# A change to a kernel

A Trainium2 kernel in Tile. Each change is traced through the code before it is run; then its result is given, and at the end why.

## The inputs

From the reference program:

~~~python
D_MODEL = 1024
BATCH = 1
SEQ = 512
DEPTH = 2
D_MIX = D_MODEL
CONV_DIM = D_MIX // 2
CONV_GROUPS = 8
CONV_WIDTH = 31
GLA_HEADS = 4
GLA_VAL_DIM = D_MIX // 2
GLA_HEAD_V = GLA_VAL_DIM // GLA_HEADS
GLA_KEY_DIM = GLA_VAL_DIM // 2
GLA_HEAD_K = GLA_KEY_DIM // GLA_HEADS
GATE_RANK = 16
GATE_TAU = 16.0
GLA_CHUNK = 64
IN_COLS = 2 * CONV_DIM + 2 * GLA_KEY_DIM + 2 * GLA_VAL_DIM + GATE_RANK
MEM_LEN = 256
X_HEADS = 4
X_HEAD_DIM = D_MODEL // X_HEADS
D_FF = int(math.ceil(8 * D_MODEL / 3 / 256) * 256)
DEEPNORM_ALPHA = (2 * DEPTH) ** 0.25
DEEPNORM_BETA = (8 * DEPTH) ** -0.25
LN_EPS = 1e-5
kernel_name = "hybrid_conv_gla_deepnorm_trunk"
_drawn_inputs = setup_inputs
def setup_inputs(seed: int = 0) -> dict:
    key = jax.random.key(seed)
    ks = jax.random.split(key, 24)
    nrm = lambda k, shape, scale: jax.random.normal(k, shape, jnp.float32) * scale
    gain = lambda k, shape: 1.0 + nrm(k, shape, 0.02)
    L = DEPTH
    return {
        "x": nrm(ks[0], (BATCH, SEQ, D_MODEL), 1.0),
        "mem": nrm(ks[1], (BATCH, MEM_LEN, D_MODEL), 1.0),
        "ln0_g": gain(ks[2], (D_MODEL,)),
        "ln0_b": nrm(ks[3], (D_MODEL,), 0.02),
        "w_in": nrm(ks[4], (L, D_MODEL, IN_COLS), D_MODEL ** -0.5),
        "w_a2": nrm(ks[5], (L, GATE_RANK, GLA_KEY_DIM), GATE_RANK ** -0.5),
        "b_a": nrm(ks[6], (L, GLA_KEY_DIM), 0.01),
        "conv_w": nrm(ks[7], (L, CONV_WIDTH, CONV_DIM), CONV_WIDTH ** -0.5),
        "conv_b": nrm(ks[8], (L, CONV_DIM), 0.02),
        "conv_ln_g": gain(ks[9], (L, CONV_DIM)),
        "conv_ln_b": nrm(ks[10], (L, CONV_DIM), 0.02),
        "gla_norm_g": gain(ks[11], (L, GLA_HEAD_V)),
        "w_mix_out": nrm(ks[12], (L, D_MIX, D_MODEL), DEEPNORM_BETA * D_MIX ** -0.5),
        "ln1_g": gain(ks[13], (L, D_MODEL)),
        "ln1_b": nrm(ks[14], (L, D_MODEL), 0.02),
        "w_xq": nrm(ks[15], (L, D_MODEL, D_MODEL), D_MODEL ** -0.5),
        "w_xkv": jnp.concatenate([
            nrm(ks[16], (L, D_MODEL, D_MODEL), D_MODEL ** -0.5),
            nrm(jax.random.fold_in(ks[16], 1), (L, D_MODEL, D_MODEL), DEEPNORM_BETA * D_MODEL ** -0.5)], axis=-1),
        "w_xo": nrm(ks[17], (L, D_MODEL, D_MODEL), DEEPNORM_BETA * D_MODEL ** -0.5),
        "ln2_g": gain(ks[18], (L, D_MODEL)),
        "ln2_b": nrm(ks[19], (L, D_MODEL), 0.02),
        "w_ffn_in": nrm(ks[20], (L, D_MODEL, 2 * D_FF), D_MODEL ** -0.5),
        "w_ffn_out": nrm(ks[21], (L, D_FF, D_MODEL), DEEPNORM_BETA * D_FF ** -0.5),
        "ln3_g": gain(ks[22], (L, D_MODEL)),
        "ln3_b": nrm(ks[23], (L, D_MODEL), 0.02),
    }
def setup_inputs(seed=0):
    import zlib
    import numpy as np
    out = dict(_drawn_inputs(seed))
    spreads = {}
    factors = {'b_a': 8.0, 'conv_b': 6.678, 'conv_ln_g': 24.45, 'conv_ln_b': 24.628, 'gla_norm_g': 21.96}
    for name, (base, spread) in spreads.items():
        noise = np.random.default_rng([zlib.crc32(name.encode()), seed]).standard_normal(out[name].shape)
        drawn = base * np.exp(spread * noise) if base else spread * noise
        out[name] = __import__('jax').numpy.asarray(drawn.astype(out[name].dtype))
    for name, factor in factors.items():
        out[name] = (out[name] * factor).astype(out[name].dtype)
    return out
~~~

## The kernel

This version passes the check below. Parts that the changes do not touch are left out, as marked.

~~~python
from contextlib import ExitStack, nullcontext
import numpy as np
import concourse.bacc as _bacc
import concourse.bass as bass
import concourse.tile as _tile
from concourse import mybir
from concourse._compat import with_exitstack
from concourse.bass_utils import run_bass_kernel_spmd
from concourse.masks import make_identity
F32 = mybir.dt.float32
F32R = mybir.dt.float32r
I32 = mybir.dt.int32
U8 = mybir.dt.uint8
AF = mybir.ActivationFunctionType
ALU = mybir.AluOpType
AX = mybir.AxisListType
P = 128
T = 512
D = 1024
L = 2
NT = T // P
NK = D // P
CD = 512
CW = 31
DFF = 2816
MEM = 256
CH = 64
RANK = 16
NCH = T // CH
XH = 4
ALPHA = (2 * L) ** 0.25
EPS = 1e-5
TAU = 16.0
QSCALE = 0.125
XSCALE = 1.0 / 16.0
RING = 4
NBLK = 15
RAW = 4
TMP = 4
EVB = 6
HP = 1500
NR = CW + 5
VS = (256.0 / 3.0) ** 2
BANKS = {"acc": 4, "tr": 2, "cv": 2}
@with_exitstack
def trunk(ctx: ExitStack, tc, a, out):
    nc = tc.nc
    PE, ACT, DVE, POOL = nc.tensor, nc.scalar, nc.vector, nc.gpsimd
    const = ctx.enter_context(tc.tile_pool(name="const", bufs=1))
    lay = ctx.enter_context(tc.tile_pool(name="lay", bufs=1))
    small = ctx.enter_context(tc.tile_pool(name="small", bufs=4))
    tmp = ctx.enter_context(tc.tile_pool(name="tmp", bufs=TMP))
    evp = ctx.enter_context(tc.tile_pool(name="evp", bufs=EVB))
    stage = ctx.enter_context(tc.tile_pool(name="stage", bufs=RAW))
    quad = ctx.enter_context(tc.tile_pool(name="quad", bufs=4))
    ring = ctx.enter_context(tc.tile_pool(name="ring", bufs=RING))
    blk = ctx.enter_context(tc.tile_pool(name="blk", bufs=NBLK))
    dram = ctx.enter_context(tc.tile_pool(name="dram", bufs=1, space=bass.MemoryType.DRAM))
    psum = ctx.enter_context(tc.tile_pool(name="psum", bufs=2, space=bass.MemoryType.PSUM))
    def f(ap):
        return ap.bitcast(F32)
    def bank(name, tag="acc"):
        return psum.tile([P, 512], F32, tag=tag, name=name, bufs=BANKS[tag])
    def block(shape, dt, name):
        return blk.tile(shape, dt, tag="b", name=name)
    def quarter(shape, name):
        return quad.tile(shape, F32, tag="s", name=name)
    ident = const.tile([P, P], F32, name="ident")
    make_identity(nc, ident)
    causal = const.tile([P, CH], U8, name="causal")
    causal_f = tmp.tile([P, T], F32, tag="t", name="causal_f")[:, :CH]
# ... lines 72 to 78 left out
    reset = const.tile([P, T], F32, name="reset")
    DVE.memset(reset, 1.0)
    DVE.memset(reset[:, 0::CH], 0.0)
    junk = const.tile([P, D], U8, name="junk")
    spin_ps = psum.tile([P, 512], F32, tag="cv", name="spin", bufs=BANKS["cv"])
    def spin(n):
        for _ in range(n):
            PE.matmul(spin_ps[:, :P], reset[:, :P], reset[:, :P], start=True, stop=True)
    spin(10)
    h = [const.tile([P, D], F32, name=f"h{i}") for i in range(NT)]
    def split(hi, lo, src, eng=DVE):
        ins = ACT.activation(hi, src, AF.Copy)
        eng.tensor_sub(lo, src, f(hi))
        return ins
    wlo = [[POOL, DVE], 0]
    def wlo_engines(*engs):
        wlo[0], wlo[1] = engs, 0
    def wlo_next():
        e = wlo[0][wlo[1] % len(wlo[0])]
        wlo[1] += 1
        return e
    def new_hT(name):
        return [[block([P, 4, T], F32R, f"hT{j}{i}_{name}") for i in range(2)] for j in range(2)]
    def mov_hT(hT):
        return lambda kt: (hT[0][kt // 4][:, kt % 4, :], hT[1][kt // 4][:, kt % 4, :])
    aside = []
    behind_act = []
    lo_end = [None]
    def behind(load):
        if aside:
            with tc.issue_after(load.ins):
                aside.pop(0)()
    def wchunk(src, nk, ncol, name, resident=False, fine=False, after=None):
        raw = stage.tile([P, 1024], F32, tag="raw", name=f"raw_{name}")
        rv = raw.rearrange("p (k c) -> p k c", k=nk)
        sv = src.rearrange("(k p) c -> p k c", p=P)
        if fine:
            for k in range(nk):
                nc.sync.dma_start(rv[:, k, :], sv[:, k, :])
        else:
            behind(nc.sync.dma_start(rv, sv))
        if resident:
            w = block([P, 2, 1024], F32R, f"w_{name}")
        else:
            w = ring.tile([P, 2, 1024], F32R, tag="w", name=f"w_{name}")
        eng, step = wlo_next(), 512 if fine else 1024
        for c0 in range(0, 1024, step):
            s = slice(c0, c0 + step)
            hold = behind_act.pop(0) if behind_act else None
            with tc.issue_after(hold.ins) if hold is not None else nullcontext():
                ACT.activation(w[:, 0, s], raw[:, s], AF.Copy)
            with tc.issue_after(after.ins) if after is not None else nullcontext():
                lo_end[0] = eng.tensor_sub(w[:, 1, s], raw[:, s], f(w[:, 0, s]))
        return (
            w[:, 0, :].rearrange("p (k c) -> p k c", k=nk),
            w[:, 1, :].rearrange("p (k c) -> p k c", k=nk),
        )
    def mm3(o, lh, ll, rh, rl, start, stop):
        PE.matmul(o, lh, rh, start=start, stop=False)
        PE.matmul(o, lh, rl, start=False, stop=False)
        return PE.matmul(o, ll, rh, start=False, stop=stop)
    def rstd_of(v, n, name):
        y = small.tile([P, n], F32, tag=f"ny{n}", name=f"y_{name}")
        t = small.tile([P, n], F32, tag=f"nt{n}", name=f"t_{name}")
        s = small.tile([P, n], F32, tag=f"ns{n}", name=f"s_{name}")
        DVE.tensor_scalar(y.bitcast(I32), v.bitcast(I32), -0.5, 1597463007.0 - 2.0 ** 31, ALU.mult, ALU.add)
        def vyy():
            if n > 1:
                DVE.tensor_mul(t, y, v)
                DVE.tensor_mul(t, t, y)
            else:
                DVE.tensor_scalar(t, y, v, y, ALU.mult, ALU.mult)
        def step(o, x, c, z):
            if n > 1:
                DVE.scalar_tensor_tensor(o, x, c, z, ALU.add, ALU.mult)
            else:
                DVE.tensor_scalar(o, x, c, z, ALU.add, ALU.mult)
        vyy()
        step(y, t, -3.0, y)
        vyy()
        step(s, t, -40.0 / 3.0, t)
        step(y, s, 80.0, y)
        return y
    def bcast_row(dst, src_row, n, q):
        q.dma_start(dst, src_row.unsqueeze(0).to_broadcast([P, n]))
    def load_gb(g, b, name, q=nc.sync):
        gb = block([P, 2, D], F32, f"gb_{name}")
        bcast_row(gb[:, 0, :], g, D, q)
        bcast_row(gb[:, 1, :], b, D, q)
        return gb
    def ln_stats(tt, name, n=2):
        return small.tile([P, n, 6], F32, tag=f"st{n}", name=f"st_{name}{tt}")
    def layer_norm(tt, sums, gb, name, hT=None, store=None):
        ht = h[tt]
        nm = small.tile([P, 1], F32, tag="nm", name=f"nm_{name}{tt}")
        v = small.tile([P, 1], F32, tag="v", name=f"v_{name}{tt}")
# ... lines 175 to 178 left out
        else:
            mv = small.tile([P, 2], F32, tag="mv", name=f"mv_{name}{tt}")
# ... lines 181 to 188 left out
        for i in range(2):
            for c0 in range(i * 512, (i + 1) * 512, 256 if tail else 512):
                s = slice(c0, c0 + (256 if tail else 512))
                DVE.scalar_tensor_tensor(ht[:, s], ht[:, s], y, gb[:, 1, s], ALU.mult, ALU.add)
                if store is not None:
                    (nc.scalar if c0 % 512 else nc.sync).dma_start(store[:, s], ht[:, s])
            if hT is None:
                continue
            pt = bank(f"lt_{name}{tt}_{i}", tag="tr")
# ... lines 198 to 203 left out
                continue
            ts_ = slice(tt * P, (tt + 1) * P)
            split(hT[0][i][:, :, ts_], hT[1][i][:, :, ts_], pv)
    def proj_feat(w, mov, specs, name, n=T, halves=False):
        work = []
        for si, (c0, ncol, evac) in enumerate(specs):
            kk = 1024 // ncol
            wcs = [wchunk(w[ci * kk * P:(ci + 1) * kk * P, c0:c0 + ncol], kk, ncol, f"{name}{si}{ci}")
                   for ci in range(NK // kk)]
            banks = [bank(f"pp_{name}{si}{m}") for m in range(ncol // P)]
            work.append((kk, wcs, banks, evac))
        parts = [(0, n // 2), (n // 2, n)] if halves else [(0, n)]
        for t0, t1 in parts:
            for kk, wcs, banks, evac in work:
                for ci, (wh, wl) in enumerate(wcs):
                    for m, bk in enumerate(banks):
                        ms = slice(m * P, (m + 1) * P)
                        for k in range(kk):
                            kt = ci * kk + k
                            mh, ml = mov(kt)
                            mm3(bk[:, t0:t1], wh[:, k, ms], wl[:, k, ms], mh[:, t0:t1],
                                ml[:, t0:t1], kt == 0, kt == NK - 1)
                if t1 == n:
                    with tc.high_priority(offset=HP):
                        for m, bk in enumerate(banks):
                            evac(m, bk[:, :n])
    def proj_tok(w, mov, c0, evac, name, groups=((0, 1), (2, 3)), after=None, pause=False):
        wcs = []
        def chunk(ci):
            wcs.append(wchunk(w[ci * 2 * P:(ci + 1) * 2 * P, c0:c0 + 512], 2, 512, f"{name}{ci}",
                              after=after if ci else None))
        for ci in range(3 if pause else 4):
            chunk(ci)
        for grp in groups:
            banks = {tt: bank(f"pt_{name}_{tt}") for tt in grp}
            for ci in range(4):
                if pause and ci == 3:
                    yield
                    chunk(3)
                    yield
                wh, wl = wcs[ci]
                for tt in grp:
                    tsl = slice(tt * P, (tt + 1) * P)
                    for k in range(2):
                        kt = ci * 2 + k
                        mh, ml = mov(kt)
                        mm3(banks[tt], mh[:, tsl], ml[:, tsl], wh[:, k, :], wl[:, k, :],
                            kt == 0, kt == NK - 1)
            with tc.high_priority(offset=HP):
                for tt in grp:
                    evac(tt, banks[tt])
            yield
    def run(gen):
        for _ in gen:
            pass
    def out_chunk(w, k, name, resident, after=None):
        return wchunk(w[k * P:(k + 1) * P, :], 1, D, f"{name}{k}", resident=resident, after=after)
    def out_proj(w, stat, name, scale, norm=None, fin=False, wcs=()):
        nk = len(stat)
        wcs = list(wcs)
        wcs += [out_chunk(w, k, name, k >= RING) for k in range(len(wcs), nk)]
        for tt in range(NT):
# ... lines 266 to 277 left out
            if norm is not None:
                st = ln_stats(tt, name, D // sw) if last else \
                    small.tile([P, 2], F32, tag="sums", name=f"sums_{name}{tt}")
# ... lines 281 to 288 left out
    def add_into(dst, src):
        POOL.dma_start(dst, src, accum_op=ALU.add, max_dma_last_dim=4096)
    class Quads:
        def __init__(self, name):
            self.name = name
            self.b = {(i, t): block([P, 2, 4, 256], F32R, f"B{i}{t}_{name}") for t in range(2) for i in range(2)}
            self.raw = {n: quarter([P, 4, 256], f"q{n}_{name}") for n in ("11", "21", "12")}
            self.d = {n: block([P, 2, 4, 256], F32R, f"{n}_{name}") for n in ("T3", "T1", "T2", "T4")}
            self.late = []
        def split_t(self, n, src, s, neg=False):
            hi, lo = self.d[n][:, 0, :, s], self.d[n][:, 1, :, s]
            if neg:
                ACT.activation(hi, src, AF.Copy, scale=-1.0)
                DVE.scalar_tensor_tensor(lo, src, -1.0, f(hi), ALU.mult, ALU.subtract)
            else:
                split(hi, lo, src)
# ... lines 305 to 318 left out
                def rest():
                    DVE.tensor_sub(r21, r11, r21)
                    self.split_t("T3", r12, s)
                    self.split_t("T2", r11, s, neg=True)
                    self.split_t("T4", r21, s)
                self.late.append(rest)
        def combine(self):
            for rest in self.late:
                rest()
            self.t = [self.d[n] for n in ("T3", "T1", "T2", "T4")]
    def load_quarter(w, kh, c0, name, raw=None):
        if raw is None:
            raw = stage.tile([P, 1024], F32, tag="raw", name=f"raw_{name}")
        nc.sync.dma_start(raw.rearrange("p (k c) -> p k c", k=4),
                          w[kh * 512:(kh + 1) * 512, c0:c0 + 256].rearrange("(k p) c -> p k c", p=P))
        return raw
    def split_quarter(raw, name):
        w = ring.tile([P, 2, 4, 256], F32R, tag="w", name=f"w_{name}")
        flat = w.rearrange("p j k c -> p j (k c)")
        split(flat[:, 0], flat[:, 1], raw)
        return w
    def swiglu_plain(w, q, j, dest, name):
# ... lines 341 to 352 left out
        with tc.high_priority(offset=HP):
            sg, uu = ([tmp.tile([P, T], F32, tag="t", name=f"{s}{j}{m}_{name}") for m in range(2)] for s in ("sg", "uu"))
# ... lines 355 to 360 left out
        def __init__(self, j0, nj, name):
            self.j0 = j0
            self.t = [[block([P, 4, T], F32R, f"p{j}{i}_{name}") for i in range(2)] for j in range(0, nj, 4)]
            self.stat = [(self.t[i // 4][0][:, i % 4, :], self.t[i // 4][1][:, i % 4, :]) for i in range(nj)]
        def second(self, j, sg, uu):
            pass
        def first(self, j, sg, uu):
            for m in range(2):
                split(*self.stat[j - self.j0 + m], sg[m])
    class PairQuads:
        PLACE = {"11": (0, 4, 6, 10), "21": (1, 5, 7, 11), "22": (2, 3, 8, 9)}
        SUMS = {"T1": 0, "T2": 1, "T4": 2, "T3": 3}
        def __init__(self, j0, name):
            self.j0 = j0
            self.t = [block([P, 2, 4, 256], F32R, f"pT{i}_{name}") for i in range(4)]
            self.b = [block([P, 2, 4, 256], F32R, f"pB{i}_{name}") for i in range(3)]
        def get(self, n, i):
            if n in self.SUMS:
                t, e = self.t[i], self.SUMS[n]
            else:
                e = self.PLACE[n][i]
                t, e = self.b[e // 4], e % 4
            return t[:, 0, e, :], t[:, 1, e, :]
        def second(self, j, sg, uu):
            i = (j - self.j0) // 2
            t3 = uu[1][:, 256:]
            DVE.tensor_sub(t3, sg[1][:, 256:], sg[0][:, 256:])
            split(*self.get("T3", i), t3)
            split(*self.get("22", i), sg[1][:, 256:])
        def first(self, j, sg, uu):
            i = (j - self.j0) // 2
            for m, n in enumerate(("11", "21")):
                split(*self.get(n, i), sg[m][:, :256])
            t1, t2, t4 = uu[0][:, :256], uu[0][:, 256:], uu[1][:, :256]
            DVE.tensor_sub(t1, sg[0][:, :256], sg[0][:, 256:])
            DVE.scalar_tensor_tensor(t2, t1, -1.0, sg[1][:, 256:], ALU.mult, ALU.subtract)
            DVE.scalar_tensor_tensor(t4, t2, -1.0, sg[1][:, :256], ALU.mult, ALU.subtract)
            split(self.t[i][:, 0, 0:2, :].rearrange("p e c -> p (e c)"),
                  self.t[i][:, 1, 0:2, :].rearrange("p e c -> p (e c)"), uu[0])
            split(*self.get("T4", i), t4)
    def quarter_of(w, c, k, u):
        v = w.rearrange("(q two p) c -> two p q c", two=2, p=P)
        return v[k][:, 2 * u:2 * u + 2, c * 512:(c + 1) * 512]
    def weight_sums(w, name):
        s = {n: [dram.tile([P, 2, 512], F32, tag=f"{n}{u}_{name}", name=f"{n}{u}_{name}") for u in range(2)]
             for n in ("S1", "S2", "S3", "S4")}
        def step(n, at, plus, u):
            nc.sync.dma_start(s[n][u], quarter_of(w, *at, u))
            add_into(s[n][u], s[plus][u] if plus in s else quarter_of(w, *plus, u))
        for n, at, plus in (("S3", (0, 0), (1, 0)), ("S2", (1, 1), "S3"), ("S1", (1, 0), (1, 1)), ("S4", (0, 1), "S2")):
            for u in range(2):
                aside.append(lambda n=n, at=at, plus=plus, u=u: step(n, at, plus, u))
        return s
    def out_proj_seven(w, sums, pq, name, scale):
        A = {"11": (0, 0), "12": (0, 1), "22": (1, 1)}
        def operand(n, u):
            raw = stage.tile([P, 1024], F32, tag="raw", name=f"raw_{n}{u}_{name}")
            src = sums[n][u] if n in sums else quarter_of(w, *A[n], u)
            nc.sync.dma_start(raw.rearrange("p (k c) -> p k c", k=2), src)
            wt = ring.tile([P, 2, 1024], F32R, tag="w", name=f"w_{n}{u}_{name}")
            split(wt[:, 0, :], wt[:, 1, :], raw)
            return wt
# ... lines 423 to 426 left out
        for n, b, g in plan:
            if g not in banks:
                banks[g] = [bank(f"fo{g}{i}_{name}", tag=tags[g]) for i in range(2)]
            ws[n] = [operand(n, u) for u in range(2)]
        def add(t, c, g, i):
            tt, cs = t * 2 + i, slice(c * 512, (c + 1) * 512)
            k = scale if (tt, c) not in seen else 1.0
            seen.add((tt, c))
            with tc.high_priority(offset=HP):
                DVE.scalar_tensor_tensor(h[tt][:, cs], h[tt][:, cs], k, banks[g][i], ALU.mult,
                                         ALU.subtract if c else ALU.add)
# ... lines 438 to 459 left out
    def swiglu_seven(w, q, j, dest, name):
# ... lines 461 to 479 left out
        def product(wq, b, banks, start, stop):
            for m in range(2):
                ms = slice(m * P, (m + 1) * P)
                for k in range(4):
                    wh, wl, bh, bl = wq[:, 0, k, ms], wq[:, 1, k, ms], b[:, 0, k, :], b[:, 1, k, :]
                    o = banks[m][:, :256]
                    PE.matmul(o, wh, bh, start=start and k == 0, stop=False, skip_group_check=True)
                    PE.matmul(o, wh, bl, start=False, stop=False, skip_group_check=True)
                    PE.matmul(o, wl, bh, start=False, stop=stop and k == 3, skip_group_check=True)
        def banks_of(s, tag):
            return [bank(n(f"{s}{m}"), tag=tag) for m in range(2)]
        def two(pool, cols, tag, s):
            return [pool.tile([P, cols], F32, tag=tag, name=n(f"{s}{m}")) for m in range(2)]
        def copies(s):
            x = two(evp, 256, "e", s)
            for m in range(2):
                ACT.activation(x[m], X[m][:, lo], AF.Copy)
            return x
        lo, hi = slice(0, 256), slice(256, 512)
        X = banks_of("fx", "acc")
        product(w1, q.b[0, 0], X, True, False)
        with tc.high_priority(offset=HP):
            x = copies("x")
        W = banks_of("fw", "cv")
        product(w7, t3, W, True, False)
        product(w6, t2, X, False, False)
        with tc.high_priority(offset=HP):
            u2 = copies("u2")
        Y = banks_of("fy", "tr")
        product(w2, q.b[1, 0], Y, True, True)
        with tc.high_priority(offset=HP):
# ... lines 511 to 515 left out
        with tc.high_priority(offset=HP):
# ... lines 517 to 522 left out
        with tc.high_priority(offset=HP):
# ... lines 524 to 530 left out
        with tc.high_priority(offset=HP):
# ... lines 532 to 537 left out
    mdram = [dram.tile([P, NK, MEM], F32, tag=f"mT{j}", name=f"mT{j}_dram") for j in range(2)]
    def mem_views(mT):
        return lambda kt: (mT[0][:, kt, :], mT[1][:, kt, :])
    def mem_again(l):
        mT = [block([P, NK, MEM], F32R, f"mT{j}_{l}") for j in range(2)]
        for j in range(2):
            POOL.dma_start(mT[j], mdram[j])
        return mem_views(mT)
    def mem_T(name):
        mT = [block([P, NK, MEM], F32R, f"mT{j}_{name}") for j in range(2)]
        mraws = block([P, 2, D], F32, f"mem_{name}")
        def load(mt, i):
            cs = slice(i * 512, i * 512 + 512)
            nc.sync.dma_start(mraws[:, mt, cs], a["mem"][0, mt * P:(mt + 1) * P, cs])
        def turn(mt, i):
            pt = bank(f"mt{mt}{i}_{name}", tag="tr")
            for k in range(4):
                last = PE.transpose(pt[:, k * P:(k + 1) * P], mraws[:, mt, (i * 4 + k) * P:(i * 4 + k + 1) * P], ident)
            ks, ms_ = slice(i * 4, i * 4 + 4), slice(mt * P, (mt + 1) * P)
            return last, split(mT[0][:, ks, ms_], mT[1][:, ks, ms_], pt.rearrange("p (k t) -> p k t", k=4))
        return mT, load, turn
    def new_K(l):
        return [block([P, NK, MEM], F32R, f"KT{j}_{l}") for j in range(2)]
    def mem_K(l, mT, KT, pr):
        proj_feat(a["w_xkv"][l], mT,
                  [(pr * 256, 256, lambda m, ps: split(KT[0][:, pr * 2 + m, :], KT[1][:, pr * 2 + m, :], ps))],
                  f"xk{pr}_{l}", n=MEM)
    def new_V(l):
        return [block([P, 2, D], F32R, f"V{j}_{l}") for j in range(2)]
    def mem_V(l, mT, V, c, **kw):
        cs = slice(c * 512, (c + 1) * 512)
        return proj_tok(a["w_xkv"][l], mT, D + c * 512,
                     lambda mt, ps: split(V[0][:, mt, cs], V[1][:, mt, cs], ps), f"xv{c}_{l}", groups=((0, 1),), **kw)
    def load_x(*tts):
        for tt in tts:
            nc.sync.dma_start(h[tt], a["x"][0, tt * P:(tt + 1) * P, :])
    mT_tiles, mem_load, mem_turn = mem_T("0")
    mT = mem_views(mT_tiles)
    lnrow = tmp.tile([P, T], F32, tag="t", name="lnrow")[:2 * NK, :P]
    V = new_V(0)
    wlo_engines(DVE)
    def first_V():
        w = a["w_xkv"][0]
        banks = [bank(f"pt_xv_first_{mt}") for mt in range(2)]
        wcs = []
        def chunk(ci, hold):
            fine = ci < 2
            behind_act.extend([hold] * (2 if fine else 1))
            wcs.append(wchunk(w[ci * 2 * P:(ci + 1) * 2 * P, D:D + 512], 2, 512, f"xv_first{ci}", fine=fine))
        def work(ci, mt):
            for k in range(2):
                kt = ci * 2 + k
                mh, ml = mT(kt)
                s = slice(mt * P, (mt + 1) * P)
                end = mm3(banks[mt], mh[:, s], ml[:, s], wcs[ci][0][:, k, :], wcs[ci][1][:, k, :], kt == 0, kt == NK - 1)
            return end
        def turn_after(end, *quarter):
            with tc.issue_after(end.ins):
                return mem_turn(*quarter)[1]
        mem_load(0, 0)
        turned, copied = mem_turn(0, 0)
        with tc.issue_after(turned.ins):
            spin(5)
        chunk(0, copied)
        mem_load(1, 0)
        copied = turn_after(work(0, 0), 1, 0)
        chunk(1, copied)
        mem_load(0, 1)
        copied = turn_after(work(1, 0), 0, 1)
        chunk(2, copied)
        mem_load(1, 1)
        copied = turn_after(work(0, 1), 1, 1)
        chunk(3, copied)
        for ci, mt in ((1, 1), (2, 0), (2, 1), (3, 0), (3, 1)):
            end = work(ci, mt)
        def evict():
            for mt in range(2):
                split(V[0][:, mt, :512], V[1][:, mt, :512], banks[mt])
        return end, lo_end[0], evict
    V0_end, lo0_end, V0_evict = first_V()
    load_x(0, 1, 2, 3)
    nc.sync.dma_start(lnrow[0:NK, :], a["ln0_g"].rearrange("(k p) -> k p", p=P))
    nc.sync.dma_start(lnrow[NK:2 * NK, :], a["ln0_b"].rearrange("(k p) -> k p", p=P))
    KT = new_K(0)
    hT = new_hT("ln0")
    with tc.high_priority(offset=HP):
        mv0 = const.tile([P, NT, 2], F32, name="mv0")
        v0 = const.tile([P, NT], F32, name="v0")
        b0 = const.tile([P, NT], F32, name="b0")
        for tt in range(NT):
            st = ln_stats(tt, "ln0")
            with tc.issue_after(lo0_end.ins):
                for i in range(2):
                    DVE.bn_stats(st[:, i, :], h[tt][:, i * 512:(i + 1) * 512])
            DVE.bn_aggr(mv0[:, tt, :], st)
        DVE.tensor_scalar(v0, mv0[:, :, 1], EPS, VS, ALU.add, ALU.mult)
        y0 = rstd_of(v0, NT, "ln0")
        chain_end = DVE.scalar_tensor_tensor(b0, mv0[:, :, 0], -1.0, y0, ALU.mult, ALU.mult)
    with tc.issue_after(chain_end.ins):
        V0_evict()
    V1 = mem_V(0, mT, V, 1, after=chain_end, pause=True)
    with tc.issue_after(V0_end.ins):
        next(V1)
    pl = bank("lncol_ps", tag="tr")
    with tc.issue_after(V0_end.ins):
        PE.transpose(pl[:, :2 * NK], lnrow, ident[:2 * NK, :2 * NK])
    lncol = const.tile([P, 2 * NK], F32, name="lncol")
    with tc.issue_after(chain_end.ins):
        DVE.tensor_copy(lncol, pl[:, :2 * NK])
    with tc.high_priority(offset=HP):
        for tt in range(NT):
            normed = ACT.activation(h[tt], h[tt], AF.Identity, scale=y0[:, tt:tt + 1], bias=b0[:, tt:tt + 1])
        with tc.issue_after(normed.ins):
            next(V1)
        for k in range(NK):
            pt = bank(f"lt_ln0_{k}", tag=("tr", "cv")[k % 2])
            for tt in range(NT):
                turned = PE.transpose(pt[:, tt * P:(tt + 1) * P], h[tt][:, k * P:(k + 1) * P], ident)
            xf = tmp.tile([P, T], F32, tag="t", name=f"xf{k}")
# ... lines 657 to 664 left out
    def residual0(*tts):
        if not gb0:
            gb0.append(load_gb(a["ln0_g"], a["ln0_b"], "ln0"))
        gb, = gb0
        for tt in tts:
            POOL.tensor_mul(h[tt], h[tt], gb[:, 0, :])
            POOL.tensor_add(h[tt], h[tt], gb[:, 1, :])
    w2 = lay.tile([6 * RANK, 256], F32R, name="w2")
    chan = lay.tile([P, 4, NR], F32, name="chan")
    for l in range(L):
        n_ = lambda s: f"{s}_{l}"
        w_in = a["w_in"][l]
        rows = stage.tile([NR, CD], F32, tag="raw", name=n_("rows"))
# ... lines 678 to 687 left out
        nba = lay.tile([P, 2], F32, name=n_("nba"), tag="nba")
        DVE.tensor_scalar(nba, chan[:, 0:2, CW + 3], -1.0, None, ALU.mult)
        gnorm = chan[:, 0, CW + 4:CW + 5]
        mov = mov_hT(hT)
        wlo_engines(DVE)
        u = block([P, 4, T], F32, n_("u"))
        accs = [quarter([P, 2, T], n_(f"acc{i}")) for i in range(2)]
# ... lines 695 to 700 left out
        dec = small.tile([P, 2, NCH], F32, tag="dec", name=n_("dec"), bufs=1)
        def conv_in(half):
            def ev_g(m, ps):
                ACT.activation(u[:, half * 2 + m, :], ps, AF.Sigmoid)
            def ev_a(m, ps):
                DVE.tensor_mul(u[:, half * 2 + m, :], u[:, half * 2 + m, :], ps)
            proj_feat(w_in, mov, [(CD + half * 256, 256, ev_g), (half * 256, 256, ev_a)], n_(f"c{half}"),
                      halves=half == 0 and l > 0)
# ... lines 709 to 721 left out
        def gates():
            R2 = 2 * RANK
            wraw = stage.tile([P, 256 + NK * RANK], F32, tag="raw", name=n_("wa_raw"))
# ... lines 725 to 728 left out
            wa = tmp.tile([P, NK, 2, RANK], F32R, tag="t", name=n_("wa"))
# ... lines 730 to 737 left out
            a_sb = tmp.tile([3 * R2, T], F32R, tag="t", name=n_("a_sb"))
# ... lines 739 to 767 left out
        if l > 0:
            mT = mem_again(l)
            KT = new_K(l)
# ... lines 771 to 773 left out
        conv_taps(1)
        def ev_q(m, ps):
            DVE.scalar_tensor_tensor(qe[:, m, :], ps, QSCALE, qe[:, m, :], ALU.mult, ALU.mult)
        def ev_k(m, ps):
            DVE.tensor_mul(ke[:, m, :], ps, ke[:, m, :])
            DVE.tensor_mul(kd[:, m, :], ps, kd[:, m, :])
# ... lines 780 to 789 left out
        S = block([P, NCH, 2, P], F32, n_("S"))
# ... lines 791 to 815 left out
        def conv_norm():
            for g in range(2):
                mv2 = small.tile([P, 2, 2], F32, tag="mv2", name=n_(f"mv2{g}"), bufs=2)
                v2 = small.tile([P, 2], F32, tag="v2", name=n_(f"v2{g}"), bufs=2)
                b2 = small.tile([P, 2], F32, tag="b2", name=n_(f"b2{g}"), bufs=2)
                pts = []
                for i in range(2):
                    tt = g * 2 + i
                    pt = bank(n_(f"cvt{tt}"), tag="cv")
                    pts.append(pt)
                    for ct in range(4):
                        PE.transpose(pt[:, ct * P:(ct + 1) * P], accs[ct // 2][:, ct % 2, tt * P:(tt + 1) * P], ident)
                    st = small.tile([P, 6], F32, tag="st1", name=n_(f"cst{tt}"))
                    DVE.bn_stats(st, pt)
                    DVE.bn_aggr(mv2[:, i, :], st)
                DVE.tensor_scalar(v2, mv2[:, :, 1], EPS, VS, ALU.add, ALU.mult)
                y2 = rstd_of(v2, 2, n_(f"cln{g}"))
                end = DVE.scalar_tensor_tensor(b2, mv2[:, :, 0], -1.0, y2, ALU.mult, ALU.mult)
                for i in range(2):
                    tt = g * 2 + i
                    for j in range(2):
                        ACT.activation(accs[j][:, :, tt * P:(tt + 1) * P],
                                       pts[i][:, j * 2 * P:(j + 1) * 2 * P].rearrange("p (c f) -> p c f", c=2),
                                       AF.Identity, scale=y2[:, i:i + 1], bias=b2[:, i:i + 1])
                yield end
            for ct in range(4):
                pt = bank(n_(f"cvb{ct}"), tag="cv")
                for tt in range(NT):
                    PE.transpose(pt[:, tt * P:(tt + 1) * P], accs[ct // 2][:, ct % 2, tt * P:(tt + 1) * P], ident)
                sl_ = tmp.tile([P, T], F32, tag="t", name=n_(f"csl{ct}"))
                ACT.activation(sl_, pt, AF.Silu, scale=chan[:, ct, 32:33], bias=chan[:, ct, 33:34])
                split(cUh[:, ct, :], cUl[:, ct, :], sl_)
        cOh = block([P, 4, T], F32R, n_("cOh"))
        cOl = block([P, 4, T], F32R, n_("cOl"))
        def ev_r(tt, ps):
            ACT.activation(gr[:, tt, :], ps, AF.Silu)
        gr = block([P, NT, 512], F32, n_("gr"))
        proj_r = proj_tok(w_in, mov, 2048, ev_r, n_("r"))
        def gla_pair(g, after=None):
            pa = [bank(n_(f"pa{g}{i}"), tag="tr") for i in range(2)]
            for ti in range(2):
                for hd in range(4):
                    hp, i = hd // 2, hd % 2
                    hb, c0 = i * CH, (ti * 2 + hp) * CH
                    for ci in range(2):
                        c = (g * 2 + ti) * 2 + ci
                        cs = slice(c * CH, (c + 1) * CH)
                        PE.matmul(pa[i][ci * CH:(ci + 1) * CH, c0:c0 + CH], ke[hb:hb + CH, hp, cs],
                                  qe[hb:hb + CH, hp, cs], start=True, stop=True)
            for i in range(2):
                for ci in range(2):
                    cs = slice(ci * CH, (ci + 1) * CH)
                    DVE.copy_predicated(attT[cs, :, i::2, cs],
                                        causal[cs].unsqueeze(1).unsqueeze(1).to_broadcast([CH, 2, 2, CH]),
                                        pa[i][cs, :4 * CH].rearrange("p (t h c) -> p t h c", t=2, h=2))
            next(proj_r, None)
            po = [bank(n_(f"po{g}{i}"), tag="tr") for i in range(2)]
            for ti in range(2):
                tt = g * 2 + ti
                for hd in range(4):
                    hp, i = hd // 2, hd % 2
                    c0 = (ti * 2 + hp) * P
                    PE.matmul(po[i][:, c0:c0 + P], attT[:, ti, hd, :], v[:, tt, hd * P:(hd + 1) * P],
                              start=(ti == 0 and hp == 0), stop=False, skip_group_check=True)
            for ti in range(2):
                for hd in range(4):
                    hp, i = hd // 2, hd % 2
                    hb, c0 = i * CH, (ti * 2 + hp) * P
                    for ci in range(2):
                        c = (g * 2 + ti) * 2 + ci
                        if c == 0:
                            continue
                        PE.matmul(po[i][ci * CH:(ci + 1) * CH, c0:c0 + P],
                                  qe[hb:hb + CH, hp, c * CH:(c + 1) * CH], S[hb:hb + CH, c, hp, :],
                                  start=False, stop=(ti == 1 and ci == 1 and hp == 1), skip_group_check=True)
            ms = small.tile([P, 8], F32, tag="ms", name=n_(f"ms{g}"), bufs=2)
            pos = [po[hd % 2][:, (ti * 2 + hd // 2) * P:(ti * 2 + hd // 2 + 1) * P] for ti in range(2) for hd in range(4)]
            for x in range(8):
                ACT.activation(junk[:, :P], pos[x], AF.Square, accum_out=ms[:, x:x + 1])
            with tc.issue_after(after.ins) if after is not None else nullcontext():
                DVE.tensor_scalar(ms, ms, VS / P, VS * EPS, ALU.mult, ALU.add)
            rs = rstd_of(ms, 8, n_(f"rms{g}"))
            for ti in range(2):
                tt = g * 2 + ti
                tsl = slice(tt * P, (tt + 1) * P)
                og = tmp.tile([P, T], F32, tag="t", name=n_(f"og{tt}"))
                for hd in range(4):
                    hs = slice(hd * P, (hd + 1) * P)
                    x = ti * 4 + hd
                    DVE.scalar_tensor_tensor(og[:, hs], pos[x], rs[:, x:x + 1], gr[:, tt, hs], ALU.mult, ALU.mult)
                pt = bank(n_(f"ogt{tt}"), tag="tr")
                for hd in range(4):
                    hs = slice(hd * P, (hd + 1) * P)
                    PE.transpose(pt[:, hs], og[:, hs], ident)
                ptv = pt.rearrange("p (h t) -> p h t", h=4)
                ACT.activation(cOh[:, :, tsl], ptv, AF.Copy, scale=gnorm)
                DVE.scalar_tensor_tensor(cOl[:, :, tsl], ptv, gnorm, f(cOh[:, :, tsl]), ALU.mult, ALU.subtract)
        if l > 0:
            V = new_V(l)
            wlo_engines(DVE)
        if l == 0:
            for j in range(2):
                aside.append(lambda j=j: nc.sync.dma_start(mdram[j], f(mT_tiles[j])))
        mem_K(l, mT, KT, 0)
        cn, end0 = conv_norm(), None
        if l == 0:
            with tc.high_priority(offset=HP):
                end0 = next(cn)
        gla_pair(0, end0)
        run(proj_r)
        wlo_engines(DVE)
        for pr in range(1, 4):
            mem_K(l, mT, KT, pr)
        for c in range(2) if l > 0 else ():
            run(mem_V(l, mT, V, c))
        wlo_engines(DVE)
        mo = [out_chunk(a["w_mix_out"][l], k, n_("mo"), True, end0) for k in range(4)] if l == 0 else []
        with tc.high_priority(offset=HP):
            end1 = next(cn)
            run(cn)
            gla_pair(1)
        mo += [out_chunk(a["w_mix_out"][l], k, n_("mo"), False, end1) for k in range(4, 8)] if l == 0 else []
        wlo_engines(DVE)
        gb = load_gb(a["ln1_g"][l], a["ln1_b"][l], n_("ln1"))
        stat = [(cUh[:, i, :], cUl[:, i, :]) for i in range(4)] + [(cOh[:, i, :], cOl[:, i, :]) for i in range(4)]
        hT = new_hT(n_("ln1"))
        out_proj(a["w_mix_out"][l], stat, n_("mo"), ALPHA, wcs=mo,
                 norm=lambda tt, st: layer_norm(tt, st, gb, n_("ln1"), hT))
        mov = mov_hT(hT)
        wlo_engines(DVE)
        w_q = a["w_xq"][l]
        oT = [(block([P, 4, T], F32R, n_(f"oTh{i}")), block([P, 4, T], F32R, n_(f"oTl{i}"))) for i in range(2)]
        def xq(hds, halves=False):
            qs = [block([P, 2, 2, T], F32R, n_(f"xq{hd}")) for hd in hds]
            proj_feat(w_q, mov, [(hd * 256, 256, lambda m, ps, q=q: split(q[:, 0, m, :], q[:, 1, m, :], ps))
                                 for hd, q in zip(hds, qs)], n_(f"xq{hds[0]}"), halves=halves)
            return qs
        def scores(hd, qh):
            pt_ = [bank(n_(f"pT{hd}_{m}"), tag="tr") for m in range(2)]
            for t2 in range(2):
# ... lines 956 to 963 left out
                mx = small.tile([P, 2], F32, tag="mx", name=n_(f"mx{hd}{t2}"))
                DVE.reduce_max(mx, s3, axis=AX.X)
                DVE.tensor_scalar(mx, mx, -XSCALE, None, ALU.mult)
                ssum = small.tile([P, 2], F32, tag="ss", name=n_(f"ss{hd}{t2}"))
                p_ = tmp.tile([P, 2, MEM], F32, tag="t", name=n_(f"p{hd}{t2}"))
# ... lines 969 to 977 left out
            PT = block([P, 2, 2, T], F32R, n_(f"PT{hd}"))
# ... lines 979 to 981 left out
        def attn_out(hd, PT):
            oh, ol = oT[hd // 2]
            for e in range(2):
                po = bank(n_(f"o{hd}{e}"), tag="cv" if hd == XH - 1 else "acc")
                es = slice(hd * 256 + e * P, hd * 256 + (e + 1) * P)
                for m in range(2):
                    mm3(po, V[0][:, m, es], V[1][:, m, es], PT[:, 0, m, :], PT[:, 1, m, :], m == 0, m == 1)
                i = (hd % 2) * 2 + e
                split(oh[:, i, :], ol[:, i, :], po)
# ... lines 991 to 1021 left out
            def norm(tt, st):
                layer_norm(tt, st, gb3, n_("ln3"), hT,
                           store=out[0, tt * P:(tt + 1) * P, :] if l == L - 1 else None)
            out_proj(w_part, p.stat, n_(f"fo{part}"), scale, norm=norm, fin=l == L - 1)
_NAMES = [
# ... lines 1027 to 1030 left out
def kernel(**inputs):
    arrays = {n: np.ascontiguousarray(np.asarray(inputs[n])) for n in _NAMES}
    nc = _bacc.Bacc("TRN2", target_bir_lowering=False, num_devices=1, dynamic_dma_scratch_size=1024)
    aps = {
        n: nc.dram_tensor(n, list(v.shape), mybir.dt.from_np(v.dtype), kind="ExternalInput").ap()
        for n, v in arrays.items()
    }
    o = nc.dram_tensor("out_0_dram", [1, T, D], F32, kind="ExternalOutput")
    with _tile.TileContext(nc, schedule_with_timeline_sim=True) as tc:
        trunk(tc, aps, o.ap())
    r = run_bass_kernel_spmd(nc, [arrays], core_ids=[0])
    return r.results[0]["out_0_dram"]
~~~

## The check

Each version is built for the chip and then run in the instruction-level simulator with its race detector on. The run must end, and the outputs must be finite and agree with the reference within bounds. A version can fail by a data race, a semaphore race, a deadlock, NaN or inf, wrong values, a read of memory that it has not written, or a refusal by the build. The simulator fills memory that was never written with NaN and refuses most reads of bytes that still belong to an earlier tile. Tile gives a tile its slot at its first write; tiles of one tag take their slots in the order in which the code first writes them, while other ready work may be reordered; a deadlock over slots is found when the kernel is built. The race detector takes semaphore waits and drains, with what follows from them, as order. Queue order serves between TensorE's matmuls and transposes, except in the row-tile case below; on another engine it does not order a compute instruction's write after an earlier compute instruction's read, whatever the distance. It also counts as data races, when nothing orders them, two engines on one PSUM bank and 32-partition quadrant, reads included; two matmuls from different row tiles of one tiling mode into one bank and quadrant; and two Pool instructions in which different Q7 cores both read or both write the same 16 partitions, the cores being counted from each operand's start partition. A wait on an engine's compute instruction covers its earlier compute instructions. Most reads of SBUF or PSUM bytes last written under another tensor's name are refused, padding included.

## Change 1, to the kernel above

~~~diff
--- before.py
+++ after.py
@@ -84,7 +84,7 @@
     def spin(n):
         for _ in range(n):
             PE.matmul(spin_ps[:, :P], reset[:, :P], reset[:, :P], start=True, stop=True)
-    spin(10)
+    spin(5)
     h = [const.tile([P, D], F32, name=f"h{i}") for i in range(NT)]
     def split(hi, lo, src, eng=DVE):
         ins = ACT.activation(hi, src, AF.Copy)
@@ -204,11 +204,11 @@
                 continue
             ts_ = slice(tt * P, (tt + 1) * P)
             split(hT[0][i][:, :, ts_], hT[1][i][:, :, ts_], pv)
-    def proj_feat(w, mov, specs, name, n=T, halves=False):
+    def proj_feat(w, mov, specs, name, n=T, halves=False, after=None):
         work = []
         for si, (c0, ncol, evac) in enumerate(specs):
             kk = 1024 // ncol
-            wcs = [wchunk(w[ci * kk * P:(ci + 1) * kk * P, c0:c0 + ncol], kk, ncol, f"{name}{si}{ci}")
+            wcs = [wchunk(w[ci * kk * P:(ci + 1) * kk * P, c0:c0 + ncol], kk, ncol, f"{name}{si}{ci}", after=after)
                    for ci in range(NK // kk)]
             banks = [bank(f"pp_{name}{si}{m}") for m in range(ncol // P)]
             work.append((kk, wcs, banks, evac))
@@ -232,8 +232,12 @@
         def chunk(ci):
             wcs.append(wchunk(w[ci * 2 * P:(ci + 1) * 2 * P, c0:c0 + 512], 2, 512, f"{name}{ci}",
                               after=after if ci else None))
-        for ci in range(3 if pause else 4):
+        for ci in range(1 if pause else 4):
             chunk(ci)
+        if pause:
+            yield
+            for ci in (1, 2):
+                chunk(ci)
         for grp in groups:
             banks = {tt: bank(f"pt_{name}_{tt}") for tt in grp}
             for ci in range(4):
@@ -558,10 +562,13 @@
         return mT, load, turn
     def new_K(l):
         return [block([P, NK, MEM], F32R, f"KT{j}_{l}") for j in range(2)]
-    def mem_K(l, mT, KT, pr):
-        proj_feat(a["w_xkv"][l], mT,
-                  [(pr * 256, 256, lambda m, ps: split(KT[0][:, pr * 2 + m, :], KT[1][:, pr * 2 + m, :], ps))],
-                  f"xk{pr}_{l}", n=MEM)
+    def later(ins):
+        return tc.issue_after(ins.ins) if ins is not None else nullcontext()
+    def mem_K(l, mT, KT, pr, after=None, evict_after=None):
+        def evac(m, ps):
+            with later(evict_after):
+                split(KT[0][:, pr * 2 + m, :], KT[1][:, pr * 2 + m, :], ps)
+        proj_feat(a["w_xkv"][l], mT, [(pr * 256, 256, evac)], f"xk{pr}_{l}", n=MEM, after=after)
     def new_V(l):
         return [block([P, 2, D], F32R, f"V{j}_{l}") for j in range(2)]
     def mem_V(l, mT, V, c, **kw):
@@ -584,8 +591,8 @@
             fine = ci < 2
             behind_act.extend([hold] * (2 if fine else 1))
             wcs.append(wchunk(w[ci * 2 * P:(ci + 1) * 2 * P, D:D + 512], 2, 512, f"xv_first{ci}", fine=fine))
-        def work(ci, mt):
-            for k in range(2):
+        def work(ci, mt, ks=(0, 1)):
+            for k in ks:
                 kt = ci * 2 + k
                 mh, ml = mT(kt)
                 s = slice(mt * P, (mt + 1) * P)
@@ -593,23 +600,27 @@
             return end
         def turn_after(end, *quarter):
             with tc.issue_after(end.ins):
-                return mem_turn(*quarter)[1]
+                return mem_turn(*quarter)
         mem_load(0, 0)
         turned, copied = mem_turn(0, 0)
         with tc.issue_after(turned.ins):
-            spin(5)
+            spin(3)
         chunk(0, copied)
         mem_load(1, 0)
-        copied = turn_after(work(0, 0), 1, 0)
+        turned, copied = turn_after(work(0, 0, (0,)), 1, 0)
         chunk(1, copied)
         mem_load(0, 1)
-        copied = turn_after(work(1, 0), 0, 1)
+        with tc.issue_after(turned.ins):
+            work(0, 0, (1,))
+            turned, copied = turn_after(work(0, 1), 0, 1)
         chunk(2, copied)
         mem_load(1, 1)
-        copied = turn_after(work(0, 1), 1, 1)
+        with tc.issue_after(turned.ins):
+            turned, copied = turn_after(work(1, 0), 1, 1)
         chunk(3, copied)
-        for ci, mt in ((1, 1), (2, 0), (2, 1), (3, 0), (3, 1)):
-            end = work(ci, mt)
+        with tc.issue_after(turned.ins):
+            for ci, mt in ((1, 1), (2, 0), (2, 1), (3, 0), (3, 1)):
+                end = work(ci, mt)
         def evict():
             for mt in range(2):
                 split(V[0][:, mt, :512], V[1][:, mt, :512], banks[mt])
@@ -620,13 +631,16 @@
     nc.sync.dma_start(lnrow[NK:2 * NK, :], a["ln0_b"].rearrange("(k p) -> k p", p=P))
     KT = new_K(0)
     hT = new_hT("ln0")
+    V1 = mem_V(0, mT, V, 1, pause=True)
+    next(V1)
+    V1_lo = lo_end[0]
     with tc.high_priority(offset=HP):
         mv0 = const.tile([P, NT, 2], F32, name="mv0")
         v0 = const.tile([P, NT], F32, name="v0")
         b0 = const.tile([P, NT], F32, name="b0")
         for tt in range(NT):
             st = ln_stats(tt, "ln0")
-            with tc.issue_after(lo0_end.ins):
+            with tc.issue_after((V1_lo if tt == NT - 1 else lo0_end).ins):
                 for i in range(2):
                     DVE.bn_stats(st[:, i, :], h[tt][:, i * 512:(i + 1) * 512])
             DVE.bn_aggr(mv0[:, tt, :], st)
@@ -635,8 +649,7 @@
         chain_end = DVE.scalar_tensor_tensor(b0, mv0[:, :, 0], -1.0, y0, ALU.mult, ALU.mult)
     with tc.issue_after(chain_end.ins):
         V0_evict()
-    V1 = mem_V(0, mT, V, 1, after=chain_end, pause=True)
-    with tc.issue_after(V0_end.ins):
+    with tc.issue_after(chain_end.ins), tc.issue_after(V0_end.ins):
         next(V1)
     pl = bank("lncol_ps", tag="tr")
     with tc.issue_after(V0_end.ins):
@@ -834,10 +847,10 @@
                 for i in range(2):
                     tt = g * 2 + i
                     for j in range(2):
-                        ACT.activation(accs[j][:, :, tt * P:(tt + 1) * P],
+                        took = ACT.activation(accs[j][:, :, tt * P:(tt + 1) * P],
                                        pts[i][:, j * 2 * P:(j + 1) * 2 * P].rearrange("p (c f) -> p c f", c=2),
                                        AF.Identity, scale=y2[:, i:i + 1], bias=b2[:, i:i + 1])
-                yield end
+                yield end, took
             for ct in range(4):
                 pt = bank(n_(f"cvb{ct}"), tag="cv")
                 for tt in range(NT):
@@ -851,7 +864,7 @@
             ACT.activation(gr[:, tt, :], ps, AF.Silu)
         gr = block([P, NT, 512], F32, n_("gr"))
         proj_r = proj_tok(w_in, mov, 2048, ev_r, n_("r"))
-        def gla_pair(g, after=None):
+        def gla_pair(g):
             pa = [bank(n_(f"pa{g}{i}"), tag="tr") for i in range(2)]
             for ti in range(2):
                 for hd in range(4):
@@ -892,8 +905,8 @@
             pos = [po[hd % 2][:, (ti * 2 + hd // 2) * P:(ti * 2 + hd // 2 + 1) * P] for ti in range(2) for hd in range(4)]
             for x in range(8):
                 ACT.activation(junk[:, :P], pos[x], AF.Square, accum_out=ms[:, x:x + 1])
-            with tc.issue_after(after.ins) if after is not None else nullcontext():
-                DVE.tensor_scalar(ms, ms, VS / P, VS * EPS, ALU.mult, ALU.add)
+            yield
+            DVE.tensor_scalar(ms, ms, VS / P, VS * EPS, ALU.mult, ALU.add)
             rs = rstd_of(ms, 8, n_(f"rms{g}"))
             for ti in range(2):
                 tt = g * 2 + ti
@@ -916,26 +929,43 @@
         if l == 0:
             for j in range(2):
                 aside.append(lambda j=j: nc.sync.dma_start(mdram[j], f(mT_tiles[j])))
-        mem_K(l, mT, KT, 0)
-        cn, end0 = conv_norm(), None
-        if l == 0:
+        cn = conv_norm()
+        if l > 0:
+            mem_K(l, mT, KT, 0)
+            run(gla_pair(0))
+            run(proj_r)
+            wlo_engines(DVE)
+            for pr in range(1, 4):
+                mem_K(l, mT, KT, pr)
+            for c in range(2):
+                run(mem_V(l, mT, V, c))
+            mo = []
             with tc.high_priority(offset=HP):
-                end0 = next(cn)
-        gla_pair(0, end0)
-        run(proj_r)
-        wlo_engines(DVE)
-        for pr in range(1, 4):
-            mem_K(l, mT, KT, pr)
-        for c in range(2) if l > 0 else ():
-            run(mem_V(l, mT, V, c))
-        wlo_engines(DVE)
-        mo = [out_chunk(a["w_mix_out"][l], k, n_("mo"), True, end0) for k in range(4)] if l == 0 else []
-        with tc.high_priority(offset=HP):
-            end1 = next(cn)
-            run(cn)
-            gla_pair(1)
-        mo += [out_chunk(a["w_mix_out"][l], k, n_("mo"), False, end1) for k in range(4, 8)] if l == 0 else []
-        wlo_engines(DVE)
+                run(cn)
+                run(gla_pair(1))
+        else:
+            with tc.high_priority(offset=HP):
+                end0, took0 = next(cn)
+            mem_K(l, mT, KT, 0, evict_after=end0)
+            gla = gla_pair(0)
+            next(gla)
+            with later(end0):
+                run(gla)
+            run(proj_r)
+            wlo_engines(DVE)
+            with tc.high_priority(offset=HP):
+                end1, took1 = next(cn)
+            for pr in range(1, 4):
+                mem_K(l, mT, KT, pr, after=end0 if pr > 1 else None, evict_after=end1 if pr > 1 else end0)
+            mo = []
+            for k in range(8):
+                behind_act.append(took1 if k > 1 else None)
+                mo.append(out_chunk(a["w_mix_out"][l], k, n_("mo"), k < 4, end1))
+                if k == 3:
+                    with tc.high_priority(offset=HP):
+                        run(cn)
+                        with later(end1):
+                            run(gla_pair(1))
         gb = load_gb(a["ln1_g"][l], a["ln1_b"][l], n_("ln1"))
         stat = [(cUh[:, i, :], cUl[:, i, :]) for i in range(4)] + [(cOh[:, i, :], cOl[:, i, :]) for i in range(4)]
         hT = new_hT(n_("ln1"))
~~~

### Trace

1. Hunks in diff order.
 - `spin(5)` for `spin(10)`: fewer matmuls into `spin_ps` (tag cv).
 - `proj_feat` gains `after`, passed to `wchunk`, which affects the lo subtraction only.
 - `proj_tok` with `pause`: chunk 0, a new yield, then chunks 1 and 2 (tags raw, w).
 - `later` is new. `mem_K` gets `after` and `evict_after`, which act on the KT splits.
 - `first_V`: `work` takes `ks`, `turn_after` returns the pair, and PE edges are added; banks acc 2, tr 2.
 - `V1` is created and advanced before the ln0 statistics; the tt=3 `bn_stats` issue after `V1_lo`.
 - The second `next(V1)` runs under two `issue_after` blocks.
 - `conv_norm` yields `(end, took)`.
 - `gla_pair` loses `after` and yields before `DVE.tensor_scalar(ms, ...)`.
 - The layer body is split by `l`, with `behind_act` used for the `mo` chunks.

2. Accumulation in `first_V`. The order is now (0,0,k=0), (0,0,k=1), (0,1), (1,0), then (1,1), (2,0), (2,1), (3,0), (3,1). For mt=0 the kt sequence is 0; 1; 2,3; 4,5; 6,7. For mt=1 it is 0,1; 2,3; 4,5; 6,7. `kt == 0` starts and `kt == NK - 1` stops each bank exactly once, and no kt is missing or doubled. The two groups sit in separate banks, so one start cannot clear the other's bits. The sums are complete.

3. Are `mT` and the weights written before each read in trace order? `turn(mt, i)` writes kt 4i..4i+3 for tokens of mt. (0,0) reads quarter (0,0). (0,1) reads quarter (1,0), turned earlier. (1,0) reads kt 2,3 of quarter (0,0) and `wcs[1]`, appended by `chunk(1, copied)`. (2,0) and (2,1) read quarters (0,1) and (1,1), both turned before the last loop. Each read has an earlier traced writer, so Tile sees a true dependency.

4. Is there a cycle in the new PE and ACT edges? turn(1,0) follows the end of work(0,0,(0,)), which needs only columns 0:512 of chunk 0; those ACT copies follow `copied` of quarter (0,0). Chunk 1's ACT copies follow copied(1,0). work(0,0,(1,)) and work(0,1) follow turned(1,0) and need chunk 0 plus quarter (1,0). turn(0,1) follows work(0,1). Chunk 2's copy follows copied(0,1). work(1,0) follows turned(0,1) and needs chunk 1. turn(1,1) follows work(1,0), and chunk 3 follows copied(1,1). Every edge points back in the trace. The tr banks: turn(0,1) takes the first slot, whose readers, the split of (0,0), carry no hold. `mem_turn` returns `last, split(...)`, so `turned` is a PE instruction and `copied` an ACT one, matching each unpack.

5. `behind_act` in `first_V`: pushes 2, 2, 1, 1; pops are two per fine chunk (step 512) and one per other chunk. It is empty when `next(V1)` begins, so V1's chunk 0 takes no stray hold.

6. V1's progress. Old: the first next gave chunks 0-2 and matmuls ci 0-2, the second gave chunk 3. New: chunk 0; then chunks 1, 2 and matmuls for ci 0-2 up to `if pause and ci == 3: yield`; then chunk 3 and a yield. Three calls are printed, `next(V1)` after creation, after `V0_evict()` and after `normed`, so the generator stands at the same point as before. The lines that finish it are left out, but they meet the same state. Chunk 3's lo subtraction loses only its `chain_end` edge; its data dependencies remain.

7. Can `V1_lo` wait on anything behind `chain_end`? V1 chunk 0 is the fifth ring tile, so it needs xv_first0 released, read by work(0,0) and work(0,1) on PE. Its raw tile is the fifth in stage, needing raw xv_first0, released by its ACT copies and subtractions. Neither touches `h` or the statistics. tt=3's `bn_stats` then follow, then `chain_end`, then `V0_evict`. V1's two acc banks fit beside the two first_V banks (4 in all). No loop. `lo_end[0]` read after `next(V1)` is indeed chunk 0's subtraction.

8. Nested `issue_after(chain_end.ins), issue_after(V0_end.ins)`: one is DVE, the other PE, and each constrains only its own engine. The passing code already nests such blocks through `wchunk`'s `after`. The edges carry no data order, so values do not rest on them.

9. The layer-0 body. `next(cn)` with g=0 uses cvt0, cvt1; the second uses cvt2, cvt3, the two cv slots again. Their release needs the ACT normalisation of g=0, which depends on `y2`, `b2` only. `accs` g=0 columns are 0:256 and g=1 columns 256:512, so the second statistics are of unnormalised convolution output as before. v2, b2 and mv2 have bufs=2 and each g takes one. The yield now returns a pair, unpacked as `end0, took0` and `end1, took1`; `run` ignores it for l > 0.

10. Held evictions and the acc banks. mem_K 0 and 1 release after end0, 2 and 3 after end1. K3's two banks may need K1's, freed after end0. K2's wait for end1, whose inputs are accs, cv banks and small tiles, none held by acc or ring. K2 and K3 weights' lo parts wait on end0, traced far earlier. A circular wait would need end1 to depend on an acc or ring release after it; `conv_norm` up to its second yield takes neither.

11. `gla_pair` as a generator. The tr slots: po holds both, ogt of ti=0 is traced before og of ti=1 reads `pos`. Does the new edge spoil the needed reordering? og of ti=1 needs rs, gr, a tmp slot and now end0 (or end1), none of which waits for ogt. For g=1, `with later(end1)` also covers `copy_predicated`; pa banks simply stay held until end1, which takes no tr bank. All callers use `run` or `next` plus `run`, so no half of a pair is dropped. `next(proj_r, None)` on the exhausted generator in g=1 returns None.

12. Slot order of tag b. Old layer 0: KT (mem_K 0), gr, cOh/cOl (gla 0), mo0-3, cUh/cUl in `run(cn)`. New: the first two `next(cn)` write no block tile, so the first writes keep that order, and `if k == 3` places `run(cn)` after mo3. Layer 1: K, gla 0, proj_r, K, V, then cn and gla 1, unchanged. If mo blocks wait for mT, that is freed by K3's matmuls and the mdram copies, popped by mem_K 0's two loads as before. K3's matmuls wait on step 10's items only.

13. `behind_act.append(took1 if k > 1 else None)` precedes one `out_chunk`, whose 1024 step pops exactly one entry; `if hold is not None` handles None. The list is empty during `gla_pair(1)` and after the loop. took1 is ACT and end1 is DVE, matching the instructions held. Chunks 4-7 go to the ring, as `k < 4` is the resident argument.

14. The removed `wlo_engines(DVE)` calls only reset an index over the one-element tuple already set, so no lo subtraction moves to Pool. No new operand, shape or memory kind appears, and no SBUF tile is added.

15. Weighing: values follow the same arithmetic, and apart from the fewer `spin` matmuls only NoSync edges and trace placement moved. The riskiest point is a slot deadlock around evictions held on end1; it closes because `yield end, took` for g=1 is reached using only cv banks and small tiles. Left-out lines of `conv_taps` and the V1 tail limit certainty slightly. The forecast is a pass.

Verdict before the run: it passes the check (chance of passing: 89 in 100).

### Result

The version passed the check. It also gave the right result on a Trainium2 chip.

## Why change 1 passed

A near version deadlocked:

~~~text
DeadlockException: Deadlock detected!
Tile w_xk0_000_1388 (needed by I-1389, InstActivation from kernel.py::129) is waiting for a slot of tag 'w' of pool 'ring' (bufs=4); all of that tag's slots are held by w_r_00_1248, w_r_01_1254, w_r_02_1259, w_r_03_1264.
Tile raw_xk2_000_1638 (needed by I-1639, InstDMACopy from kernel.py::119) is waiting for a slot of tag 'raw' of pool 'stage' (bufs=4); all of that tag's slots are held by raw_xk0_000_1386, raw_xk0_001_1391, raw_xk1_000_1574, raw_xk1_001_1579.
Tile pa10_0_1822 (needed by I-1824, InstMatmult from kernel.py::876) is waiting for a slot of tag 'tr' of pool 'psum' (bufs=2); all of that tag's slots are held by ogt0_0_1467, ogt1_0_1479.
[cut]
~~~

From that version to this one:

~~~diff
--- before.py
+++ after.py
@@ -945,9 +945,9 @@
                 run(gla_pair(1))
         else:
-            gla = gla_pair(0)
-            next(gla)
             with tc.high_priority(offset=HP):
                 end0, took0 = next(cn)
             mem_K(l, mT, KT, 0, evict_after=end0)
+            gla = gla_pair(0)
+            next(gla)
             with later(end0):
                 run(gla)
~~~

The easiest place to break is the order of `mem_K(l, mT, KT, 0, evict_after=end0)` and the first `next(gla)`. That `next` also runs `next(proj_r, None)`, which writes four `w_r` chunks, the whole `ring` (bufs=4). They stay held until group `(2, 3)` has multiplied, which happens only at `run(proj_r)`.

Here `mem_K` 0 takes and frees its two ring tiles first, and no other ring tile is written between `next(gla)` and `run(proj_r)`.

The near version puts `next(gla)` above `mem_K` 0. Its message shows `w_xk0_000` waiting while `w_r_00` to `w_r_03` hold tag `w`. By the rule that tiles of one tag are first written in code order, the `pp_xk0` acc banks must be written before those of tokens 2 and 3. Their matmuls need `w_xk0`, which needs the `w_r` slots, which need the group `(2, 3)` matmuls: a cycle. The acc leg is read from the code, since the message names no acc tile. The `raw_xk2` and `pa10_0` waits are likely downstream.

The version before the change already had `mem_K` 0 ahead of `gla_pair(0, end0)`.

The trace in hindsight. The forecast was right. Step 1 has a slip that changes nothing: it says that `after` and `evict_after` of `mem_K` both act on the KT splits, but `after` goes through `proj_feat` to the lo subtraction of the weights, as step 10 has it. The deciding step is incomplete: step 10 tests acc and ring only against waits on `end0` and `end1`, and step 12 orders only tag b. Neither notes that `next(gla)` leaves `proj_r` suspended with all four ring slots, so that `mem_K` 0 must not stand between `next(gla)` and `run(proj_r)`; step 15 names another place as the riskiest. The run settles the doubts of steps 7, 10 and 11 about slot cycles for this version. Step 6 rested on the left-out last part of the V1 sequence, and step 15 admits the unseen `conv_taps`.

To carry over. When a change splits a generator or moves its first step, list the slots that each suspended generator still holds, nested ones included, and check that the work that frees them does not wait, by data, by the order of a tag or by an added edge such as `issue_after`, for a tile that needs one of them and is first written before the generator is resumed.
